# A change to a kernel

A Trainium2 kernel in raw Bass. Each change is traced through the code before it is run; then its result is given, and at the end why.

## The inputs

From the reference program:

~~~python
D_MODEL = 1024
BATCH = 1
SEQ = 512
DEPTH = 1
HEAD_DIM = 64
HEADS_PER_GROUP = 4
DILATED_GROUPS = ((128, 1), (512, 4), (2048, 16))
N_GROUPS = len(DILATED_GROUPS)
N_ATTN_HEADS = N_GROUPS * HEADS_PER_GROUP
ATTN_WIDTH = N_ATTN_HEADS * HEAD_DIM
ATTN_OUT_WIDTH = HEADS_PER_GROUP * HEAD_DIM
ROT_DIM = HEAD_DIM // 4
ROPE_THETA = 500000.0
BLOCK = 128
POOL_WINDOWS = (2, 4, 8, 16)
POOL_GROUP_WIDTH = 128
POOL_WIDTH = len(POOL_WINDOWS) * POOL_GROUP_WIDTH
N_BRANCHES = 2
IN_WIDTH = 3 * ATTN_WIDTH + POOL_WIDTH + N_BRANCHES * D_MODEL
D_FF = 2816
RMS_EPS = 1e-6
DEPTH_2 = 2
CHUNK = 64
N_MIXERS = 2
N_HEADS = 16
HEAD_DIM_2 = D_MODEL // N_HEADS
IDX_HEADS = 8
IDX_DIM = 64
TOPK_MAX = 256
Q_BLOCK = 128
ROPE_THETA_2 = 10000.0
SSM_GROUP = 16
N_GROUPS_2 = D_MODEL // SSM_GROUP
SSM_STATE = 64
CONV_W = 3
EPS = 1e-6
NEG = -1e30
N_ATTN = (DEPTH_2 + 1) // 2
N_SSM = DEPTH_2 // 2
IN_COLS = 3 * D_MODEL + IDX_HEADS * IDX_DIM + IDX_DIM + IDX_HEADS
def setup_inputs(seed=0):
    out = dict(first_inputs(seed))
    for name, value in second_inputs(seed + 1).items():
        if name != "x":
            out[name + "_2"] = value
    return out
def setup_inputs(seed=0):
    import zlib
    import numpy as np
    out = dict(_drawn_inputs(seed))
    spreads = {}
    factors = {'ffn1_norm': 5.332,
     'mix_norm': 5.013,
     'pool_scale': 5.573,
     'ffn2_norm': 6.749,
     'norm_mix_2': 8.0,
     'norm_ffn_2': 6.393,
     'attn_q_gain_2': 8.0,
     'attn_k_gain_2': 8.0,
     'ssm_a_re_2': 64.0,
     'ssm_a_im_2': 35.64,
     'ssm_log_dt_2': 43.32,
     'ssm_b_re_2': 46.888,
     'ssm_b_im_2': 48.896,
     'ssm_c_re_2': 46.64,
     'ssm_c_im_2': 51.92,
     'ffn_conv_b_2': 6.872}
    for name, (base, spread) in spreads.items():
        noise = np.random.default_rng([zlib.crc32(name.encode()), seed]).standard_normal(out[name].shape)
        drawn = base * np.exp(spread * noise) if base else spread * noise
        out[name] = __import__('jax').numpy.asarray(drawn.astype(out[name].dtype))
    for name, factor in factors.items():
        out[name] = (out[name] * factor).astype(out[name].dtype)
    return out
~~~

## The kernel

This version passes the check below. Parts that the changes do not touch are left out, as marked.

~~~python
from contextlib import ExitStack
import numpy as np
import concourse.bass as bass
from concourse import mybir
F32 = mybir.dt.float32
I32 = mybir.dt.int32
ALU = mybir.AluOpType
ACT = mybir.ActivationFunctionType
AX = mybir.AxisListType
P = 128
T = 512
D = 1024
KC = D // P
F = 2816
FC = F // P
# ... lines 16 to 23 left out
HALF = T // 2
HD = 64
# ... lines 26 to 41 left out
CONST = {}
def shape_constants():
# ... lines 44 to 71 left out
    first = band & (kj >= P)
# ... lines 73 to 103 left out
def vector_rows():
    at = 0
    for name, n in (("ffn1_norm", 8), ("mix_norm", 8), ("ffn2_norm", 8), ("final_norm", 8), ("norm_mix_2", 16),
# ... lines 107 to 116 left out
def glu_events():
    events = [(1, 0, "P1"), (1, 0, "P5")] + [("plain", p, w) for p in range(2) for w in range(2)]
    events += [(1, 0, name) for name in ("P6", "P7", "P2", "P4", "P3")] + [(1, 1, name) for name in PAIR_ORDER]
    return events + [(b, w, name) for b in (2, 3) for w in range(2) for name in PAIR_ORDER]
STRASSEN_DOWN = (0, 1, 3)
PAIR_ORDER = ("P1", "P6", "P7", "P5", "P2", "P4", "P3")
GROUPS = ((0, 4), (4, 8), (8, 11))
def pair_steps(p):
    if p == 0:
# ... lines 126 to 133 stand in the diff
        events += [("down", q, name) for name in ("P1", "P6", "P7", "P5", "slot0", "slot1", "P2", "P4", "P3")]
    return events
GLU = {name: n + 1 for n, name in enumerate(glu_events())}
EVENTS = [{name: n + 1 for n, name in enumerate(ffn_events(k))} for k in range(4)]
FFN_SLOTS = [FC + (3 * (KC // 2) if k in STRASSEN_DOWN else KC) for k in range(4)]
FFN_TILES = [len(EVENTS[k]) for k in range(4)]
def running(counts):
    return [sum(counts[:k]) for k in range(len(counts))]
# ... lines 142 to 148 stand in the diff
SSM_SLOTS, SSM_TILES = 8, 4 + 3 * 2 * 7
_order = [("ffn0", FFN_SLOTS[0], FFN_TILES[0]), ("mix1", M1_SLOTS, M1_TILES), ("ffn1", FFN_SLOTS[1], FFN_TILES[1]),
          ("mix2", M2_SLOTS, M2_TILES), ("ffn2", FFN_SLOTS[2], FFN_TILES[2]), ("ssm", SSM_SLOTS, SSM_TILES),
          ("ffn3", FFN_SLOTS[3], FFN_TILES[3])]
SLOT0, TILE0 = {}, {}
_n = _e = 0
for _name, _s, _t in _order:
    SLOT0[_name], TILE0[_name] = _n, _e
# ... lines 157 to 159 left out
NORM_OF_FFN = (0, 2, 5, 7)
STAGES = ("ffn0", "mix1", "ffn1", "mix2", "ffn2", "ssm", "ffn3")
def slot_frees():
    frees = {}
    def put(n, e):
        frees[n] = e
    for k in range(4):
# ... lines 167 to 173 stand in the diff
                    put(n + FC + 3 * q + g, e + EVENTS[k]["down", q, name])
            continue
        n, e = n + FC, e + EVENTS[k]["tile", 0] - 1
        for q in range(4):
            put(n + 2 * q, e + 2 * q + 1)
            put(n + 2 * q + 1, e + 2 * q + 2)
    n, e = SLOT0["mix1"], TILE0["mix1"]
    for s in range(3):
        put(n + s, e + 4 * s + 4)
    n, e = n + 3, e + 12
    for s in range(6 + 8):
        put(n + s, e + 7 * s + 7)
    n, e = n + 14, e + 7 * 14
    for s in range(2):
        put(n + s, e + 2 * s + 2)
    n, e = n + 2, e + 4
    for s in range(3):
        put(n + s, e + 16)
    n, e = n + 3, e + 16
    for s in range(4):
        put(n + s, e + 7 * s + 7)
    n, e = SLOT0["mix2"], TILE0["mix2"]
    put(n, e + 2)
    put(n + 1, e + 4)
# ... lines 198 to 226 left out
def build(nc, a, out, stop=None):
    ctx = ExitStack()
    with ctx:
# ... lines 230 to 233 left out
        xT = sb("xT", [P, KC, T])
        hT = sb("hT", [P, KC, T])
# ... lines 236 to 241 left out
        acc = sb("acc", [P, T])
        sq = sb("sq", [P, 2, T])
        rs = sb("rs", [P, T])
# ... lines 245 to 248 left out
        ps = ctx.enter_context(nc.psum_tensor("ps", [P, 8, T], F32))
        def C(name, rows=P):
            lo, hi = CONST[name]
            return const[0:rows, lo:hi]
        def vec(name, k):
            row = VROWS[name] + k
            if name == "ffn_conv_w_2":
                row = VROWS[name] + P * (k // CONV_ROWS) + k % CONV_ROWS
            return vcol[:, row // P, row % P:row % P + 1]
        def small(name):
            k = ("mean", "root", "rinv", "mean2", "root2", "rinv2").index(name)
            return norm_small[:, k * NB:(k + 1) * NB]
# ... lines 261 to 275 left out
        hx = phase[:, FC * T:FC * T + 3 * (KC // 2) * HALF].rearrange("p (s c t) -> p s c t", s=3, c=KC // 2)
        quadrants = [act_t[:, 2 * w:2 * w + 2, :].rearrange("p j t -> p (j t)") for w in range(2)]
# ... lines 278 to 314 left out
        tile_done = sem("tile_done")
        x_turned = sem("x_turned")
        v_cleared = sem("vector_rows_cleared")
        x_ready = sem("x_ready")
        sq_ready = sem("sq_ready")
        sq_added = sem("sq_added")
        sum_done = sem("sum_done")
        root_done = sem("root_done")
        rinv_done = sem("rinv_done")
        spread_done = sem("spread_done")
# ... lines 325 to 327 left out
        h_scaled = sem("h_scaled")
        h_ready = sem("h_ready")
        silu_done = sem("silu_done")
        gated = sem("gated")
# ... lines 332 to 340 left out
        v_chunks = sem("values1_chunks")
# ... lines 342 to 375 left out
        h_mixed = sem("h_combined")
        g_mixed = sem("gated_combined")
        u_copied = sem("first_products_copied")
        quad = sem("quadrant_steps")
# ... lines 380 to 382 left out
        def slot_wait(pe, n):
            pe.wait_ge(w_loaded[n % RING], 16 * (n // RING + 1))
# ... lines 385 to 397 left out
        def strassen_loads(sp, k, wa, wb, wd, b_off, after_first=None, before_down=None):
            n0 = SLOT0[f"ffn{k}"]
# ... lines 400 to 413 left out
        def wtile(n, c, chunks, lo, hi):
            width = {KC: WCOL, FC // 2: WCOL}[chunks]
            return ring[:, n % RING, c * width + lo:c * width + hi]
        def h_before(norm):
            return KC * (norm - (norm > 3))
        def down_pe(pe, k, after_half=None):
            n0, e0 = SLOT0[f"ffn{k}"], TILE0[f"ffn{k}"]
            norm, p0 = NORM_OF_FFN[k], FC * k
            nd = n0 + FC
            for q in range(4):
                for s in range(2):
                    slot_wait(pe, nd + 2 * q + s)
                    for t in range(2):
                        m = 2 * q + t
                        if s == 0 and q >= 2:
                            pe.wait_ge(x_ready, KC * (norm + 1) + m - 3)
                        if s == 0 and q == 0 and t == 0:
                            pe.wait_ge(last_copied, FC * (k - 2) + 2 * (NP - 1) + 1)
                            pe.wait_ge(quad, quad_up(k, NP - 1, 0, 5))
                        for c in range(FC // 2):
                            f = s * (FC // 2) + c
                            if q == 0 and t == 0:
                                pe.wait_ge(gated, p0 + 2 * (f // 2) + 2)
# ... lines 437 to 452 left out
        def left_of(blocks, sums):
            a11, a12, a21, a22 = blocks
            s1, s2, s4 = sums
            return {"P1": a11, "P2": a12, "P3": s4, "P4": a22, "P5": s1, "P6": s2, "P7": a21}
        COMBINED_AT = {"P5": 1, "P6": 2, "P7": 3, "P3": 4}
        def combine_pool(pool, k):
            n0, i = SLOT0[f"ffn{k}"], COMBINED0[k]
            slots = [(n0 + s, up_blocks(n0 + s), KC // 2) for s in range(FC)]
            if k in STRASSEN_DOWN:
                for q in range(KC // 2):
                    for g, (lo, hi) in enumerate(GROUPS):
# ... lines 464 to 469 stand in the diff
                pool.wait_ge(combined, i + 1)
                pool.tensor_tensor(s2, s1, a11, ALU.subtract).then_inc(combined, 1)
                pool.tensor_tensor(a21, a11, a21, ALU.subtract).then_inc(combined, 1)
                pool.wait_ge(combined, i + 2)
                pool.tensor_tensor(s4, a12, s2, ALU.subtract).then_inc(combined, 1)
                i += 4
        T1_AT, T2_AT, T3_AT, T4_AT = 1, 2, 3, 4
        MIXED_OF = {"P5": T1_AT, "P6": T2_AT, "P7": T3_AT, "P4": T4_AT}
        def h_mix_dve(dve, k):
            i, h0 = 4 * k, h_before(NORM_OF_FFN[k])
            lo, hi = slice(0, KC // 2), slice(KC // 2, KC)
            b11, b12, b21, b22 = (hT[:, c, t * HALF:(t + 1) * HALF] for c in (lo, hi) for t in range(2))
            t1, t2, t4 = (hx[:, s] for s in range(3))
            dve.wait_ge(h_ready, h0 + KC // 2)
            dve.tensor_tensor(t1, b12, b11, ALU.subtract).then_inc(h_mixed, 1)
            dve.wait_ge(h_ready, h0 + KC)
            dve.wait_ge(h_mixed, i + T1_AT)
            dve.tensor_tensor(t2, b22, t1, ALU.subtract).then_inc(h_mixed, 1)
            dve.tensor_tensor(b12, b22, b12, ALU.subtract).then_inc(h_mixed, 1)
            dve.wait_ge(h_mixed, i + T2_AT)
            dve.tensor_tensor(t4, b21, t2, ALU.subtract).then_inc(h_mixed, 1)
        def quad_up(k, p, w, step):
# ... lines 492 to 497 stand in the diff
            right = {"P1": lambda c: hT[:, c, 0:HALF], "P2": lambda c: hT[:, KC // 2 + c, 0:HALF],
# ... lines 499 to 507 stand in the diff
                            if k >= 2:
                                pe.wait_ge(last_copied, FC * (k - 2) + 2 * (p - 1) + w + 1)
                            elif w == 0:
                                pe.wait_ge(silu_done, FC * k + 2 * (p - 1) + 1)
                            else:
                                pe.wait_ge(gated, FC * k + 2 * (p - 1) + 1)
                    if name == "P2":
                        pe.wait_ge(u_copied, COPIES0[k] + 2 * p + w + 1)
                    if name == "P4":
                        pe.wait_ge(quad, quad_up(k, p, w, 2))
                    if name == "P3":
                        pe.wait_ge(quad, quad_up(k, p, w, 3))
                    if p >= 1 and name in ("P6", "P7", "P5"):
                        pe.wait_ge(quad, quad_up(k, p - 1, w, {"P6": 1, "P7": 4, "P5": 5}[name]))
                    if name in COMBINED_AT:
# ... lines 523 to 534 stand in the diff
                    mm.then_inc(tile_done, 1)
        def strassen_down_pe(pe, k, between=None):
            n0 = SLOT0[f"ffn{k}"] + FC
            x0 = KC * (NORM_OF_FFN[k] + 1)
            def right(name, r):
                b11, b12, b21, b22 = (gT[:, (4 * r + j) * HALF:(4 * r + j + 1) * HALF] for j in range(4))
                return {"P1": b11, "P2": b21, "P3": b22, "P4": gx(r, 2), "P5": gx(r, 0), "P6": gx(r, 1), "P7": b12}[name]
            for q in range(KC // 2):
                bank_of = {name: 4 * (q % 2) + b for name, b in
                           (("P1", 0), ("P2", 0), ("P6", 1), ("P7", 2), ("P4", 2), ("P5", 3), ("P3", 3))}
                for half, names in enumerate((("P1", "P6", "P7", "P5"), ("P2", "P4", "P3"))):
                    for g, (lo, hi) in enumerate(GROUPS):
                        n, last = n0 + 3 * q + g, hi == NP
                        if half == 0:
                            slot_wait(pe, n)
                        for name in names:
                            if half == 0 and g == 0 and q < 2:
                                free = {"P1": 0, "P6": 1, "P7": 4, "P5": 5}[name]
                                if free:
                                    pe.wait_ge(quad, quad_up(k, NP - 1, q, free))
                                elif k >= 2:
                                    pe.wait_ge(last_copied, FC * (k - 2) + 2 * (NP - 1) + q + 1)
                                elif q == 0:
                                    pe.wait_ge(silu_done, FC * k + 2 * (NP - 1) + 1)
                                else:
                                    pe.wait_ge(gated, FC * k + 2 * (NP - 1) + 1)
                            if half == 0 and g == 0 and q >= 2:
                                if name == "P1":
                                    pe.wait_ge(quad, quad_down(k, q - 2, 7))
                                elif name == "P6":
                                    pe.wait_ge(quad, quad_down(k, q - 2, 1))
                                    if k == 3:
                                        pe.wait_ge(s_out_c, 2 * (q - 1) - 1)
                                else:
                                    pe.wait_ge(x_ready, x0 + 2 * (q - 2) + (1 if name == "P7" else 2))
                                    if k == 3 and name == "P7":
                                        pe.wait_ge(s_out_c, 2 * (q - 1))
                            if name == "P2" and g == 0:
                                pe.wait_ge(u_copied, COPIES0[k] + FC + q + 1)
                            if name == "P4" and g == 0:
                                pe.wait_ge(quad, quad_down(k, q, 4))
                            if name == "P3" and g == 0:
                                pe.wait_ge(quad, quad_down(k, q, 5))
                            if k < 2 and q == 1 and g == 0 and name == "P5":
                                ada_sum_pe(pe, k, 5)
                            if name in COMBINED_AT:
                                pe.wait_ge(combined, COMBINED0[k] + 4 * (FC + 3 * q + g) + COMBINED_AT[name])
# ... lines 582 to 593 left out
        def up_step(dve, k, p, w, step):
# ... lines 595 to 597 left out
            dve.wait_ge(tile_done, TILE0[f"ffn{k}"] + EVENTS[k]["up", p, w, name])
            if step == 1:
                dve.wait_ge(u_copied, COPIES0[k] + 2 * p + w + 1)
                ins = dve.tensor_tensor(u, u, ps[:, bank + 1, 0:HALF], ALU.add)
            elif step == 2:
                dve.wait_ge(quad, quad_up(k, p, w, 1))
                ins = dve.tensor_tensor(c22, u, ps[:, bank + 2, 0:HALF], ALU.add)
            elif step == 3:
                dve.wait_ge(quad, quad_up(k, p, w, 2))
# ... lines 607 to 610 left out
            ins.then_inc(quad, 1)
        def g_mix_dve(dve, k, r):
            i = G_MIXED0[k] + 4 * r
            b11, b12, b21, b22 = (gT[:, (4 * r + j) * HALF:(4 * r + j + 1) * HALF] for j in range(4))
            t1, t2, t4 = (gx(r, s) for s in range(3))
            dve.wait_ge(gated, FC * k + 2 * r + 2)
            dve.tensor_tensor(t1, b12, b11, ALU.subtract).then_inc(g_mixed, 1)
            dve.wait_ge(g_mixed, i + T1_AT)
            dve.tensor_tensor(t2, b22, t1, ALU.subtract).then_inc(g_mixed, 1)
            dve.tensor_tensor(b12, b22, b12, ALU.subtract).then_inc(g_mixed, 1)
            dve.wait_ge(g_mixed, i + T2_AT)
            dve.tensor_tensor(t4, b21, t2, ALU.subtract).then_inc(g_mixed, 1)
        def g_mix_last_dve(dve, k):
            dve.wait_ge(tile_done, TILE0[f"ffn{k}"] + EVENTS[k]["up", NP - 1, 1, "P4"])
            for r in range(8, NP):
                g_mix_dve(dve, k, r)
# ... lines 627 to 642 stand in the diff
            for p in range(NP):
                first(p, 0)
                if p == 0:
                    for n in range(3):
                        ada_load(act, k, n)
                    first(p, 1)
                else:
                    ada_load(act, k, SLAB_AT[p - 1, 1, 5] + 3)
                silu(p)
                if p >= 1:
                    first(p, 1)
                ada_load(act, k, SLAB_AT[p, 0, 5] + 3)
                after(p)
                ada_load(act, k, SLAB_AT[p, 1, 3] + 3)
            ada_load(act, k, SLAB_AT[NP - 1, 1, 5] + 3)
            ada_load(act, k, SLAB_AT[NP - 1, 1, 5] + 4)
        def strassen_silu_dve(dve, k, after=lambda p: None):
# ... lines 660 to 666 stand in the diff
                        if step in (3, 5):
                            ada_slab_dve(dve, k, SLAB_AT[p, w, step])
                x, y, g = quadrants[0], quadrants[1], gT[:, 4 * p * HALF:4 * (p + 1) * HALF]
                dve.wait_ge(silu_done, p0 + 2 * p + 1)
                dve.tensor_tensor(g[:, 0:HALF], x[:, 0:HALF], ps[:, 4, 0:HALF], ALU.mult).then_inc(gated, 1)
                dve.wait_ge(silu_done, p0 + 2 * p + 2)
                dve.wait_ge(quad, quad_up(k, p, 1, 5))
                dve.tensor_tensor(g[:, HALF:], x[:, HALF:], y[:, HALF:], ALU.mult).then_inc(gated, 1)
# ... lines 675 to 678 left out
        def strassen_down_act(act, k, after):
            e0 = TILE0[f"ffn{k}"]
            for q in range(KC // 2):
                act.wait_ge(tile_done, e0 + EVENTS[k]["down", q, "P1"])
                act.wait_ge(quad, quad_down(k, q - 1, 4) if q else quad_up(k, NP - 1, 1, 5))
                act.activation(u2[:, 0, :], ps[:, 4 * (q % 2), 0:HALF], ACT.Copy).then_inc(u_copied, 1)
                after(q)
        def strassen_residual_dve(dve, k, factor, add=None):
            e0, x0 = TILE0[f"ffn{k}"], KC * (NORM_OF_FFN[k] + 1)
            u, c22 = u2[:, 0, :], u2[:, 1, :]
            for q in range(KC // 2):
# ... lines 690 to 692 left out
                def done(name):
                    dve.wait_ge(tile_done, e0 + EVENTS[k]["down", q, name])
# ... lines 695 to 702 left out
                dve.wait_ge(u_copied, COPIES0[k] + FC + q + 1)
                done("P6")
                dve.tensor_tensor(u, u, ps[:, bank + 1, 0:HALF], ALU.add).then_inc(quad, 1)
                dve.wait_ge(quad, at(1))
                quadrant(two, 0, u).then_inc(quad, 1)
                quadrant(one, 1, u).then_inc(quad, 1)
                slab(1)
                done("P7")
                dve.tensor_tensor(c22, u, ps[:, bank + 2, 0:HALF], ALU.add).then_inc(quad, 1)
# ... lines 712 to 715 left out
                dve.wait_ge(quad, at(4))
                dve.tensor_tensor(c22, c22, ps[:, bank + 3, 0:HALF], ALU.add).then_inc(quad, 1)
                dve.wait_ge(quad, at(5))
                quadrant(two, 1, c22).then_inc(quad, 1)
                slab(3)
                done("P2")
                quadrant(one, 0, ps[:, bank, 0:HALF]).then_inc(quad, 1)
                done("P4")
                quadrant(two, 0, ps[:, bank + 2, 0:HALF]).then_inc(x_ready, 1)
# ... lines 725 to 727 left out
                quadrant(one, 1, ps[:, bank + 3, 0:HALF]).then_inc(x_ready, 1)
# ... lines 729 to 732 left out
        def square(act, n, m):
            o = nth(n)
            act.wait_ge(x_ready, KC * n + m + 1)
            if m >= 2:
                act.wait_ge(sq_added, (KC - 1) * o + m - 1)
            elif o:
                act.wait_ge(*((sq_added, (KC - 1) * o) if m == 0 else (sum_done, o)))
            act.activation(sq[:, m % 2, :], xT[:, m, :], ACT.Square).then_inc(sq_ready, 1)
# ... lines 741 to 753 left out
        def residual_dve(dve, n, tile, bank_of, factor, after=None, squares=True):
# ... lines 755 to 766 left out
        NORM_BANK = 4
# ... lines 768 to 775 left out
        def norm_sums_pe(pe, n):
            o = nth(n)
            pe.wait_ge(sq_added, (KC - 1) * (o + 1))
            sum_columns(pe, acc, 0)
            if n == 3:
                pe.wait_ge(sq2_added, KC - 1)
                sum_columns(pe, acc2, 2 * NB)
            keep_warm(pe, NORM_BANK, WARM[0])
            pe.wait_ge(sq_ready, KC * (o + 1))
            mm = sum_columns(pe, sq[:, (KC - 1) % 2, :], NB)
            if n == 3:
                pe.wait_ge(sq2_ready, KC)
                mm = sum_columns(pe, sq2[:, (KC - 1) % 2, :], 3 * NB)
            mm.then_inc(sum_done, 1)
        def norm_pe(pe, n):
            if n == 0:
                pe.wait_ge(s_vcol, 2)
            norm_sums_pe(pe, n)
            keep_warm(pe, NORM_BANK + 1, WARM[1])
            pe.wait_ge(rinv_done, RINV[nth(n)])
            pe.matmul(ps[:, NORM_BANK + 1, :], C("ones"), rs[:, :], start=True, stop=True).then_inc(spread_done, 1)
            keep_warm(pe, NORM_BANK, WARM[2] if n in (5, 6, 7) else WARM[3])
# ... lines 798 to 801 left out
        def spread_dve(dve, dst, x):
            return dve.tensor_tensor(dst[:, :].rearrange("p (i t) -> p i t", i=NB),
                                     C("ident").unsqueeze(1).to_broadcast([P, NB, P]),
                                     small(x).unsqueeze(2).to_broadcast([P, NB, P]), ALU.mult)
        def total_dve(dve, dst, at):
            return dve.tensor_reduce(small(dst), ps[:, NORM_BANK, at:at + 2 * NB].rearrange("p (s i) -> p i s", s=2),
                                     mybir.AxisListType.X, ALU.add)
        def norm_dve(dve, n, gain, shifted=False, by_residue_of_4=False):
            def from_natural(x):
                return x.rearrange("p (k r) -> p r k", r=STRIDE) if by_residue_of_4 else x
            def to_order(x):
                return x.rearrange("p (r k) -> p r k", r=STRIDE) if by_residue_of_4 else x
            signal = h_scaled if shifted else h_ready
            o, r = nth(n), RINV[nth(n)]
            dve.wait_ge(sum_done, o + 1)
            total_dve(dve, "mean", 0).then_inc(rinv_done, 1)
            dve.wait_ge(root_done, ROOTS[o])
            dve.reciprocal(small("rinv"), small("root")).then_inc(rinv_done, 1)
            dve.wait_ge(rinv_done, r - 1)
            if o:
                dve.wait_ge(spread_done, SPREADS[o] - 1)
            spread_dve(dve, rs, "rinv").then_inc(rinv_done, 1)
            dve.wait_ge(spread_done, SPREADS[o])
            for c in range(KC):
                dve.scalar_tensor_tensor(to_order(hT[:, c, :]), from_natural(xT[:, c, :]), gain(c),
                                         from_natural(ps[:, NORM_BANK + 1, :]), ALU.mult, ALU.mult)\
                    .then_inc(signal, 1)
# ... lines 829 to 887 left out
        RINV = [3, 6, 9, 18, 21, 24, 27]
        ROOTS = [1, 2, 3, 5, 6, 7, 8]
        SPREADS = [1, 2, 3, 5, 6, 7, 8]
        def shift_act(act, n, first, shift, after=None):
            for c in range(KC):
                act.wait_ge(h_scaled, first + c + 1)
                act.activation(hT[:, c, :], hT[:, c, :], ACT.Identity, bias=shift(c)).then_inc(h_ready, 1)
                if after is not None:
                    after(c)
        SLABS = 6 * KC
        UP_STEPS = [(p, w) for p in range(NP) for w in range(2)]
        SLAB_AT = {(p, w, step): 4 * p + 2 * w + (step == 5) for p, w in UP_STEPS for step in (3, 5)}
# ... lines 900 to 910 left out
        def ada_slab_dve(dve, l, s):
            j, c = s // KC, s % KC
            part, slab = ada_acc[j % 2], ada_slab[s % 3]
            dve.wait_ge(slab_loaded[s % 3], 16 * (SLABS // 3 * l + s // 3 + 1))
            if c == 0:
                if j >= 2 or l:
                    dve.wait_ge(ada_sum, 6 * l + j - 1)
                ins = dve.tensor_scalar(part, slab, cond[:, c:c + 1], None, ALU.mult)
            else:
                dve.wait_ge(ada_step, SLABS * l + s)
                ins = dve.scalar_tensor_tensor(part, slab, cond[:, c:c + 1], part, ALU.mult, ALU.add)
            ins.then_inc(ada_step, 1)
# ... lines 923 to 938 left out
        def shift_of(l, part, c):
            at = (6 * l + part) * KC + c
            return mod[:, at:at + 1]
# ... lines 942 to 944 left out
        def out_combine_pool(pool, at, n, q, steps=range(4)):
            i = 16 * at + 4 * q
            a11, a12, a21, a22 = out_blocks(n)
            w1, w2, w4 = mixes(n, KC // 2)
            if 0 in steps:
                pool.wait_ge(w_loaded[n % RING], 16 * (n // RING + 1))
                pool.tensor_tensor(w1, a21, a22, ALU.add).then_inc(o_combined, 1)
            if 1 in steps:
                pool.wait_ge(o_combined, i + 1)
                pool.tensor_tensor(w2, w1, a11, ALU.subtract).then_inc(o_combined, 1)
            if 2 in steps:
                pool.tensor_tensor(a21, a11, a21, ALU.subtract).then_inc(o_combined, 1)
            if 3 in steps:
                pool.wait_ge(o_combined, i + 2)
                pool.tensor_tensor(w4, a12, w2, ALU.subtract).then_inc(o_combined, 1)
        def out_bases(q):
            return 0 if q % 2 else 4
        def out_mix_dve(dve, at, c, b11, b12, b21, b22, t1, t2, t4, steps=range(4)):
# ... lines 963 to 1004 left out
        def outputs_act(act, at, e, after):
            for q in range(KC // 2):
                act.wait_ge(tile_done, e + 7 * q + 1)
                if q:
                    act.wait_ge(o_quad, 28 * at + 7 * (q - 1) + 4)
                act.activation(u2[:, 0, :], ps[:, out_bases(q), 0:HALF], ACT.Copy).then_inc(o_copied, 1)
                if q:
                    after(2 * q - 2)
                    after(2 * q - 1)
            after(KC - 2)
            after(KC - 1)
# ... lines 1016 to 1053 left out
        e1, n1 = TILE0["mix1"], SLOT0["mix1"]
        E_SLOTS, E_PZ, E_BR, E_OUT1 = 12, 110, 114, 130
# ... lines 1056 to 1296 left out
        def mix1_act(act):
# ... lines 1298 to 1305 left out
            def first(s, bank):
# ... lines 1307 to 1365 left out
        def mix1_dve(dve):
            lo, hi = slice(0, KC // 2), slice(KC // 2, KC)
            b11, b12, b21, b22 = (hT[:, c, t * HALF:(t + 1) * HALF] for c in (lo, hi) for t in range(2))
            t1, t2, t3, t4 = (token_mix[:, n] for n in range(4))
# ... lines 1370 to 1526 left out
        def mix1_pool(pool):
# ... lines 1528 to 1545 left out
            for g, win in enumerate(POOLS):
# ... lines 1547 to 1555 left out
                mean = pool_s[k % 2]
# ... lines 1557 to 1635 left out
        e2, n2 = TILE0["mix2"], SLOT0["mix2"]
# ... lines 1637 to 1684 left out
        def mix2_pe(pe):
# ... lines 1686 to 1693 left out
            for t in range(4):
                if t % 2 == 0:
                    slot_wait(pe, n2 + t // 2)
                gemm(ps[:, t, :], n2 + t // 2, t % 2, lambda c: hT[:, c, :],
                     first=(lambda c: pe.wait_ge(h_ready, hn + c + 1)) if t == 0 else None)
# ... lines 1699 to 1822 left out
        def mix2_act(act):
# ... lines 1824 to 1850 left out
            for t in range(17):
                if t >= 1:
# ... lines 1853 to 1856 left out
                    act.activation(rbuf[v % 2][:, :], ps[:, 4 + v % 2, :], ACT.Sqrt, bias=C("eps"),
                                   scale=1.0 / HD).then_inc(s_hroot, 1)
# ... lines 1859 to 1893 left out
        def mix2_dve(dve):
# ... lines 1895 to 1948 left out
            def head_norm(v):
                dve.wait_ge(s_hroot, v + 1)
                dve.reciprocal(rbuf[v % 2][:, :], rbuf[v % 2][:, :]).then_inc(s_hn, 1)
# ... lines 1952 to 1967 left out
            def late_norm(v, step):
                if step < 2:
                    half = rbuf[v % 2][:, step * HALF:(step + 1) * HALF]
                    dve.wait_ge(s_hroot, v + 1)
                    dve.reciprocal(half, half).then_inc(s_hlate, 1)
# ... lines 1973 to 1980 left out
            for st in range(NU2 + 2):
# ... lines 1982 to 1985 left out
                if 1 <= st <= NU2:
# ... lines 1987 to 1989 left out
                    dve.reciprocal(sum2[:, o:o + 2], sum2[:, o:o + 2]).then_inc(s_inv2, 1)
# ... lines 1991 to 2006 left out
                    dve.wait_ge(s_t2, u + 1)
                    if u >= 2:
                        dve.wait_ge(s_pv2, u - 1)
                    dve.tensor_copy(pt2[u % 2][:, 1, 0:w], ps[:, 5, 0:w]).then_inc(s_tcd, 1)
            mix_heads(2, (2, 3))
# ... lines 2012 to 2023 stand in the diff
            at = (row % 2) * 2 * FC + half * FC
            return vcol[:, 2 + row // 2, bass.ds(p + at, 1)] if not isinstance(p, int) else \
                vcol[:, 2 + row // 2, at + p:at + p + 1]
        def conv_bias(l, half, p):
            at = l * 2 * FC + half * FC
            return vcol[:, 5, bass.ds(p + at, 1)] if not isinstance(p, int) else vcol[:, 5, at + p:at + p + 1]
        def strassen_conv_act(act, k):
            e0, p0, l = TILE0[f"ffn{k}"], FC * k, k - 2
            def first(p, w):
                act.wait_ge(tile_done, e0 + EVENTS[k]["up", p, w, "P1"])
                if p >= 1:
                    act.wait_ge(quad, quad_up(k, p - 1, w, 5))
                act.activation(u2[:, w, :], ps[:, 4 * w, 0:HALF], ACT.Copy).then_inc(u_copied, 1)
            def last(p, w):
                act.wait_ge(tile_done, e0 + EVENTS[k]["up", p, w, "P2"])
                if p >= 1:
                    act.wait_ge(taps, TAPS * l + 8 * (p - 1) + 4 * w + 4)
                act.activation(quadrants[w][:, 0:HALF], ps[:, 4 * w, 0:HALF], ACT.Copy).then_inc(last_copied, 1)
            def base(p, w):
                if p >= 1:
                    act.wait_ge(gated, p0 + 2 * p)
                for i in (1, 0):
                    act.wait_ge(quad, quad_up(k, p, w, 4 if i else 5))
# ... lines 2047 to 2051 left out
            def silu(p):
                for i in (1, 0):
                    act.wait_ge(taps, TAPS * l + 8 * p + (6 if i else 8))
                    act.activation(convolved[1][i], convolved[1][i], ACT.Silu).then_inc(silu_done, 1)
# ... lines 2056 to 2069 left out
        def strassen_conv_dve(dve, k):
            p0, l = FC * k, k - 2
# ... lines 2072 to 2124 left out
        DECAY, TURNS = 0, 1
# ... lines 2126 to 2336 left out
        def ssm_turned_act(act, step):
            act.wait_ge(s_par, step + 1)
            if step == 0:
                for n in range(2):
                    for b in range(2):
                        act.activation(CT[n][:, 4 * b:4 * b + 4, :],
                                       ps[:, 4 + 2 * n + b, :].rearrange("p (c s) -> p c s", c=4), ACT.Copy,
                                       scale=1.0 - 2.0 * n).then_inc(s_parc, 1)
# ... lines 2345 to 2586 left out
        def nearest(act, u):
# ... lines 2588 to 2590 left out
            for j in range(4):
                act.activation(frac[:, b, j * NK:(j + 1) * NK], steps, ACT.Copy,
                               scale=par[:, TURNS, 4 * u + j:4 * u + j + 1]).then_inc(s_near, 1)
# ... lines 2594 to 2616 left out
        def ssm_act(act):
# ... lines 2618 to 2633 left out
            def first(b, w):
                act.wait_ge(tile_done, e3 + GLU[b, w, "P1"])
# ... lines 2636 to 2640 left out
                act.wait_ge(tile_done, e3 + GLU[b, 0, "P2"])
# ... lines 2642 to 2711 left out
                dve.wait_ge(tile_done, e3 + GLU[b, w, ("P6", "P7", "P5", "P4", "P3")[step - 1]])
# ... lines 2713 to 2745 left out
                dve.wait_ge(tile_done, e3 + GLU[b, 1, "P2"])
# ... lines 2747 to 2771 left out
                pool.tensor_scalar(x[:, j * NK:(j + 1) * NK], C("ones"), par[:, DECAY, 4 * u + j:4 * u + j + 1], 0.0,
                                   ALU.mult, ALU.add).then_inc(s_decay, 1)
# ... lines 2774 to 2863 left out
        def positions_load(sp):
            sp.wait_ge(sum_done, 3)
            sp.wait_ge(spread_done, 3)
            sp.dma_start(rs[:, :].bitcast(I32), a["positions_2"].to_broadcast([P, T])).then_inc(s_pos, 16)
# ... lines 2868 to 2874 left out
        def _(sp):
# ... lines 2876 to 2889 left out
            if on(4):
                up = a["ffn_w_up_2"]
# ... lines 2892 to 2900 left out
            if stop is not None:
                sp.wait_ge(x_ready, KC * {0: 2, 1: 3, 2: 4, 3: 6, 4: 7, 5: 8}[stop])
        @block.tensor
        def _(pe):
            pe.wait_ge(s_const, 16)
            for m in range(KC):
                if m % 2 == 0:
                    pe.wait_ge(s_xrows[m // 2], 16)
                if m >= 4:
                    pe.wait_ge(x_ready, m - 3)
# ... lines 2911 to 2917 left out
                mm = pe.transpose(ps[:, 5 + j // 4, (j % 4) * P:(j % 4 + 1) * P], v_rows[:, j, :], C("ident"))
            mm.then_inc(s_vbank, 1)
            norm_pe(pe, 0)
            strassen_up_pe(pe, 0)
            strassen_down_pe(pe, 0)
            mix1_norm_pe(pe)
# ... lines 2924 to 2930 stand in the diff
            if on(3):
                norms_pe(pe)
                mix2_pe(pe)
                norm_pe(pe, 5)
            if on(4):
# ... lines 2936 to 2938 left out
                norm_pe(pe, 6)
            if on(5):
                ssm_pe(pe)
                norm_pe(pe, 7)
# ... lines 2943 to 2947 left out
        def _(act):
            for m in range(KC):
                square(act, 0, m)
            late_loads(act)
            act.wait_ge(s_vbank, 1)
            act.activation(vcol[:, 0:4, :], ps[:, 5, :].rearrange("p (j d) -> p j d", j=4), ACT.Copy).then_inc(s_vcol, 1)
            act.activation(vcol[:, 4:6, :], ps[:, 6, 0:2 * P].rearrange("p (j d) -> p j d", j=2),
                           ACT.Copy).then_inc(s_vcol, 1)
            act.wait_ge(s_vcol, 2)
            act.activation(cond[:, :], vcol[:, 0, VROWS["c_2"]:VROWS["c_2"] + KC], ACT.Silu).then_inc(cond_done, 1)
            norm_act(act, 0)
            strassen_silu_act(act, 0)
            def square_and_gain(q):
                for m in range(2 * q, 2 * q + 2):
                    square(act, 1, m)
                    act.activation(hT[:, m, :], xT[:, m, :], ACT.Copy, scale=vec("mix_norm", m)).then_inc(h_scaled, 1)
            strassen_down_act(act, 0, square_and_gain)
            norm_act(act, 1)
# ... lines 2966 to 2972 stand in the diff
                def squares(q):
                    for m in range(2 * q, 2 * q + 2):
                        square(act, 3, m)
                        square_final(act, m)
# ... lines 2977 to 2987 stand in the diff
                ssm_turned_act(act, 0)
                ssm_turned_act(act, 1)
                for m in range(KC):
                    square(act, 6, m)
                    if m == 3:
                        ssm_turned_act(act, 2)
                    if m == 5:
                        ssm_turned_act(act, 3)
                        ssm_turned_act(act, 4)
# ... lines 2997 to 3007 stand in the diff
                out_act(act, KC // 2 - 1)
        @block.vector
        def _(dve):
            for m in range(KC):
                dve.wait_ge(x_turned, m + 1)
                dve.tensor_copy(xT[:, m, :], ps[:, m % 4, :]).then_inc(x_ready, 1)
# ... lines 3014 to 3017 left out
            norm_dve(dve, 0, lambda c: vec("ffn1_norm", c))
            dve.wait_ge(cond_done, 1)
            h_mix_dve(dve, 0)
            strassen_silu_dve(dve, 0)
            strassen_residual_dve(dve, 0, lambda m: 0.5, lambda m: add_square(dve, 1, m))
            mix1_norm_dve(dve)
# ... lines 3024 to 3032 stand in the diff
                    add_square_final(dve, m)
                strassen_residual_dve(dve, 1, lambda m: 0.5, add_both)
            if on(3):
                norms_dve(dve)
                mix2_dve(dve)
                norm_dve(dve, 5, lambda c: modg[:, KC + c:KC + c + 1], shifted=True)
            if on(4):
                h_mix_dve(dve, 2)
                strassen_conv_dve(dve, 2)
                ssm_prepare_dve(dve)
                residual_dve(dve, 6, TILE0["ffn2"] + EVENTS[2]["tile", 0] - 1, lambda m: m % 4, lambda m: shift_of(0, 5, m),
                             after={1: lambda: ssm_matrices_dve(dve), 5: lambda: ssm_skip_dve(dve)})
                norm_dve(dve, 6, lambda c: modg[:, 2 * KC + c:2 * KC + c + 1], shifted=True, by_residue_of_4=True)
            if on(5):
                ssm_dve(dve)
                norm_dve(dve, 7, lambda c: modg[:, 3 * KC + c:3 * KC + c + 1], shifted=True)
            if on(6):
                h_mix_dve(dve, 3)
                strassen_conv_dve(dve, 3)
                strassen_residual_dve(dve, 3, lambda m: shift_of(1, 5, m))
# ... lines 3053 to 3093 left out
~~~

## The check

Each version is built for the chip and then run in the instruction-level simulator with its race detector on. The run must end, and the outputs must be finite and agree with the reference within bounds. A version can fail by a data race, a semaphore race, a deadlock, NaN or inf, wrong values, a read of memory that it has not written, or a refusal by the build. The simulator fills memory that was never written with NaN and refuses most reads of bytes that still belong to an earlier tile.

## Change 1, to the kernel above

~~~diff
--- before.py
+++ after.py
@@ -126,8 +126,12 @@
         order = [(w, name) for name in ("P1", "P2") for w in range(2)]
         return order + [(w, name) for w in range(2) for name in ("P6", "P7", "P5", "P4", "P3")]
     return [(w, name) for w in range(2) for name in PAIR_ORDER]
+PLAIN_FIRST = 1
 def ffn_events(k):
     events = [("up", p, w, name) for p in range(NP) for w, name in pair_steps(p)]
+    if k == PLAIN_FIRST:
+        first = [("up", 0, 0, "A"), ("up", 0, 0, "B")] + [("up", 0, 1, name) for name in PAIR_ORDER]
+        events = first + [x for x in events if x[1] > 0]
     if k not in STRASSEN_DOWN:
         return events + [("tile", m) for m in range(KC)]
     for q in range(KC // 2):
@@ -142,7 +146,8 @@
 Q_UP, Q_DOWN = 5, 7
 COPIES0 = running([FC + (KC // 2 if k in STRASSEN_DOWN else 0) for k in range(4)])
 QUADS0 = running([FC * Q_UP + (KC // 2 * Q_DOWN if k in STRASSEN_DOWN else 0) for k in range(4)])
-COMBINED0 = running([4 * (FC + (3 * (KC // 2) if k in STRASSEN_DOWN else 0)) for k in range(4)])
+COMBINED0 = running([4 * (FC + (3 * (KC // 2) if k in STRASSEN_DOWN else 0) - (k == PLAIN_FIRST)) for k in range(4)])
+COMBINED0[PLAIN_FIRST] -= 4
 G_MIXED0 = running([4 * NP if k in STRASSEN_DOWN else 0 for k in range(4)])
 M1_SLOTS, M1_TILES = 3 + 6 + 8 + 2 + 3 + 4, 12 + 7 * 6 + 7 * 8 + 4 + 16 + 7 * 4
 M2_SLOTS, M2_TILES = 2 + 1 + 3 + 8 + 1 + 4, 4 + 1 + 1 + 12 + 16 + 4 + 7 * 4
@@ -167,7 +172,7 @@
         n, e = SLOT0[f"ffn{k}"], TILE0[f"ffn{k}"]
         for b in range(FC // 2):
             for w in range(2):
-                put(n + 2 * b + w, e + EVENTS[k]["up", b, w, "P3"])
+                put(n + 2 * b + w, e + EVENTS[k]["up", b, w, "B" if (k, b, w) == (PLAIN_FIRST, 0, 0) else "P3"])
         if k in STRASSEN_DOWN:
             for q in range(KC // 2):
                 for g, name in enumerate(("slot0", "slot1", "P3")):
@@ -464,6 +469,9 @@
                         n = n0 + FC + 3 * q + g
                         slots.append((n, down_blocks(n, hi - lo), hi - lo))
             for n, (a11, a12, a21, a22), chunks in slots:
+                if k == PLAIN_FIRST and n == n0:
+                    i += 4
+                    continue
                 s1, s2, s4 = mixes(n, chunks)
                 pool.wait_ge(w_loaded[n % RING], 16 * (n // RING + 1))
                 pool.tensor_tensor(s1, a21, a22, ALU.add).then_inc(combined, 1)
@@ -492,6 +500,63 @@
             return QUADS0[k] + Q_UP * (2 * p + w) + step
         def quad_down(k, q, step):
             return QUADS0[k] + Q_UP * FC + Q_DOWN * q + step
+        PLAIN_BANK = 6
+        def plain_pe(pe, n):
+            def chunk(c):
+                if c == 0:
+                    slot_wait(pe, n)
+                    pe.wait_ge(x_ready, 2 * KC + 6)
+                pe.wait_ge(h_scaled, KC + c + 1)
+                for j in range(2):
+                    mm = pe.matmul(ps[:, PLAIN_BANK + j, :], wtile(n, c, KC, j * P, (j + 1) * P), hT[:, c, :],
+                                   start=(c == 0), stop=(c == KC - 1))
+                    if c == KC - 1:
+                        mm.then_inc(tile_done, 1)
+                if c < KC - 1:
+                    mm.then_inc(v_chunks, 1)
+            chunk(0)
+            chunk(1)
+            norm_sums_pe(pe, 2)
+            chunk(2)
+            chunk(3)
+            pe.wait_ge(rinv_done, RINV[2])
+            pe.matmul(ps[:, NORM_BANK + 1, :], C("ones"), rs[:, :], start=True, stop=True).then_inc(spread_done, 1)
+            for c in range(4, KC):
+                chunk(c)
+        def plain_dve(dve):
+            k, e0, h0 = PLAIN_FIRST, TILE0[f"ffn{PLAIN_FIRST}"], h_before(NORM_OF_FFN[PLAIN_FIRST])
+            lo, hi = slice(0, KC // 2), slice(KC // 2, KC)
+            b11, b12, b21, b22 = (hT[:, c, t * HALF:(t + 1) * HALF] for c in (lo, hi) for t in range(2))
+            t1, t2, t4 = (hx[:, s] for s in range(3))
+            dve.wait_ge(sum_done, 3)
+            total_dve(dve, "mean", 0).then_inc(rinv_done, 1)
+            dve.wait_ge(root_done, ROOTS[2])
+            dve.reciprocal(small("rinv"), small("root")).then_inc(rinv_done, 1)
+            dve.wait_ge(rinv_done, RINV[2] - 1)
+            dve.wait_ge(spread_done, SPREADS[2] - 1)
+            spread_dve(dve, rs, "rinv").then_inc(rinv_done, 1)
+            dve.wait_ge(spread_done, SPREADS[2])
+            for c in range(KC):
+                if c < KC - 1:
+                    dve.wait_ge(v_chunks, KC - 1 + c + 1)
+                else:
+                    dve.wait_ge(tile_done, e0 + EVENTS[k]["up", 0, 0, "B"])
+                dve.tensor_tensor(hT[:, c, :], hT[:, c, :], ps[:, NORM_BANK + 1, :], ALU.mult).then_inc(h_ready, 1)
+                if c == KC // 2 - 1:
+                    dve.wait_ge(h_ready, h0 + KC // 2)
+                    dve.tensor_tensor(t1, b12, b11, ALU.subtract).then_inc(h_mixed, 1)
+            dve.wait_ge(h_ready, h0 + KC)
+            dve.wait_ge(h_mixed, 4 * k + T1_AT)
+            dve.tensor_tensor(t2, b22, t1, ALU.subtract).then_inc(h_mixed, 1)
+            dve.tensor_tensor(b12, b22, b12, ALU.subtract).then_inc(h_mixed, 1)
+            dve.wait_ge(u_copied, COPIES0[k] + 1)
+            for j in range(2):
+                dve.tensor_tensor(quadrants[0][:, j * T:(j + 1) * T], ps[:, PLAIN_BANK + j, :], acc[:, :], ALU.mult)\
+                    .then_inc(quad, 4 if j else 1)
+            dve.wait_ge(h_mixed, 4 * k + T2_AT)
+            dve.tensor_tensor(t4, b21, t2, ALU.subtract).then_inc(h_mixed, 1)
+            ada_slab_dve(dve, k, SLAB_AT[0, 0, 3])
+            ada_slab_dve(dve, k, SLAB_AT[0, 0, 5])
         def strassen_up_pe(pe, k):
             n0, e0 = SLOT0[f"ffn{k}"], TILE0[f"ffn{k}"]
             norm, h0 = NORM_OF_FFN[k], h_before(NORM_OF_FFN[k])
@@ -499,9 +564,19 @@
                      "P3": lambda c: hT[:, KC // 2 + c, HALF:], "P4": lambda c: hx[:, 2, c],
                      "P5": lambda c: hx[:, 0, c], "P6": lambda c: hx[:, 1, c], "P7": lambda c: hT[:, c, HALF:]}
             bank_of = {"P1": 0, "P2": 0, "P6": 1, "P7": 2, "P4": 2, "P5": 3, "P3": 3}
+            first_w = 0
+            if k == PLAIN_FIRST:
+                first_w = 1
+                plain_pe(pe, n0)
             for p in range(NP):
-                for w, name in pair_steps(p):
+                for w, name in pair_steps(p) if p or k != PLAIN_FIRST else [(1, name) for name in PAIR_ORDER]:
                     n = n0 + 2 * p + w
+                    if k == PLAIN_FIRST and p == 0:
+                        if name == "P6":
+                            pe.wait_ge(h_ready, h0 + KC)
+                            pe.wait_ge(u_copied, COPIES0[k] + 1)
+                        if name == "P7":
+                            pe.wait_ge(quad, quad_up(k, 0, 0, 5))
                     if name == "P1":
                         slot_wait(pe, n)
                         if p >= 1:
@@ -523,12 +598,12 @@
                         pe.wait_ge(combined, COMBINED0[k] + 4 * (2 * p + w) + COMBINED_AT[name])
                     if k < 2 and w == 1 and name == "P5" and p in SUM_AT:
                         ada_sum_pe(pe, k, SUM_AT[p])
-                    if p == 0 and w == 0 and name in MIXED_OF:
+                    if p == 0 and w == first_w and name in MIXED_OF:
                         pe.wait_ge(h_mixed, 4 * k + MIXED_OF[name])
                     left = left_of(up_blocks(n), mixes(n, KC // 2))[name]
                     opens = name in ("P1", "P6", "P7", "P5")
                     for c in range(KC // 2):
-                        if p == 0 and w == 0 and name in ("P1", "P2"):
+                        if p == 0 and w == first_w and name in ("P1", "P2"):
                             pe.wait_ge(h_ready, h0 + (c if name == "P1" else KC // 2 + c) + 1)
                         mm = pe.matmul(ps[:, 4 * w + bank_of[name], 0:HALF], left[:, c], right[name](c),
                                        start=(opens and c == 0), stop=(c == KC // 2 - 1), skip_group_check=True)
@@ -627,16 +702,24 @@
         def strassen_silu_act(act, k, after=lambda p: None):
             e0, p0 = TILE0[f"ffn{k}"], FC * k
             def first(p, w):
+                if (k, p, w) == (PLAIN_FIRST, 0, 0):
+                    act.wait_ge(spread_done, SPREADS[2])
+                    act.activation(acc[:, :], ps[:, NORM_BANK + 1, :], ACT.Copy).then_inc(u_copied, 1)
+                    return
                 act.wait_ge(tile_done, e0 + EVENTS[k]["up", p, w, "P1"])
                 if p >= 1:
                     act.wait_ge(quad, quad_up(k, p - 1, w, 5))
                 act.activation(u2[:, w, :], ps[:, 4 * w, 0:HALF], ACT.Copy).then_inc(u_copied, 1)
             def silu(p):
                 x = quadrants[0]
-                act.wait_ge(tile_done, e0 + EVENTS[k]["up", p, 0, "P2"])
-                if p >= 1:
-                    act.wait_ge(gated, p0 + 2 * (p - 1) + 1)
-                act.activation(x[:, 0:HALF], ps[:, 0, 0:HALF], ACT.Silu).then_inc(silu_done, 1)
+                if (k, p) == (PLAIN_FIRST, 0):
+                    act.wait_ge(quad, quad_up(k, 0, 0, 5))
+                    act.activation(x[:, 0:HALF], x[:, 0:HALF], ACT.Silu).then_inc(silu_done, 1)
+                else:
+                    act.wait_ge(tile_done, e0 + EVENTS[k]["up", p, 0, "P2"])
+                    if p >= 1:
+                        act.wait_ge(gated, p0 + 2 * (p - 1) + 1)
+                    act.activation(x[:, 0:HALF], ps[:, 0, 0:HALF], ACT.Silu).then_inc(silu_done, 1)
                 ada_load(act, k, SLAB_AT[p, 0, 3] + 3)
                 act.wait_ge(quad, quad_up(k, p, 0, 5))
                 act.activation(x[:, HALF:], x[:, HALF:], ACT.Silu).then_inc(silu_done, 1)
@@ -660,7 +743,7 @@
             p0 = FC * k
             for p in range(NP):
                 for w in range(2):
-                    for step in range(1, 6):
+                    for step in range(1, 6) if (k, p, w) != (PLAIN_FIRST, 0, 0) else ():
                         if p >= 1 and w == 0 and step == 2:
                             dve.wait_ge(gated, p0 + 2 * p)
                         up_step(dve, k, p, w, step)
@@ -2012,12 +2095,14 @@
             mix_heads(3, range(4))
             outputs_dve(dve, 1, 5, e2 + E2_OUT, lambda m: shift_of(0, 2, m))
         def mix2_pool(pool):
+            for q in range(1):
+                out_combine_pool(pool, 1, n2 + 15 + q, q)
             for u, (pair, i) in enumerate(UNITS2):
                 pool.wait_ge(s_inv2, u + 1)
                 for s in range(2):
                     x, o = soft2[u % 3][:, s, 0:(i + 1) * P], 2 * (u % 3) + s
                     pool.tensor_scalar(x, x, sum2[:, o:o + 1], 0.0, ALU.mult, ALU.add).then_inc(s_norm2, 1)
-            for q in range(KC // 2):
+            for q in range(1, KC // 2):
                 out_combine_pool(pool, 1, n2 + 15 + q, q)
         def conv_weight(l, tap, half, p):
             row = l * 3 + tap
@@ -2924,7 +3009,6 @@
             if on(1):
                 pe.wait_ge(s_late, 32)
                 mix1_pe(pe)
-                norm_pe(pe, 2)
             if on(2):
                 strassen_up_pe(pe, 1)
                 strassen_down_pe(pe, 1)
@@ -2966,7 +3050,10 @@
             if on(1):
                 act.wait_ge(s_late, 32)
                 mix1_act(act)
-                outputs_act(act, 0, e1 + E_OUT1, lambda m: square(act, 2, m))
+                def square_and_weight(m):
+                    square(act, 2, m)
+                    act.activation(hT[:, m, :], xT[:, m, :], ACT.Copy, scale=vec("ffn2_norm", m)).then_inc(h_scaled, 1)
+                outputs_act(act, 0, e1 + E_OUT1, square_and_weight)
                 norm_act(act, 2)
             if on(2):
                 strassen_silu_act(act, 1, lambda p: tables_act(act) if p == 4 else None)
@@ -2977,11 +3064,11 @@
                 strassen_down_act(act, 1, squares)
             if on(3):
                 norms_act(act)
-                shift_act(act, 4, KC, lambda c: shift_of(0, 0, c))
+                shift_act(act, 4, 2 * KC, lambda c: shift_of(0, 0, c))
                 mix2_act(act)
                 outputs_act(act, 1, e2 + E2_OUT, lambda m: square(act, 5, m))
                 norm_act(act, 5)
-                shift_act(act, 5, 2 * KC, lambda c: shift_of(0, 3, c))
+                shift_act(act, 5, 3 * KC, lambda c: shift_of(0, 3, c))
             if on(4):
                 strassen_conv_act(act, 2)
                 ssm_prepare_act(act)
@@ -2997,11 +3084,11 @@
                     if m == 5:
                         ssm_begin_act(act)
                 norm_act(act, 6)
-                shift_act(act, 6, 3 * KC, lambda c: shift_of(1, 0, c))
+                shift_act(act, 6, 4 * KC, lambda c: shift_of(1, 0, c))
             if on(5):
                 ssm_act(act)
                 norm_act(act, 7)
-                shift_act(act, 7, 4 * KC, lambda c: shift_of(1, 3, c))
+                shift_act(act, 7, 5 * KC, lambda c: shift_of(1, 3, c))
             if on(6):
                 strassen_conv_act(act, 3)
                 strassen_down_act(act, 3, lambda q: out_act(act, q - 1) if q else None)
@@ -3024,9 +3111,8 @@
             if on(1):
                 dve.wait_ge(s_late, 32)
                 mix1_dve(dve)
-                norm_dve(dve, 2, lambda c: vec("ffn2_norm", c))
             if on(2):
-                h_mix_dve(dve, 1)
+                plain_dve(dve)
                 strassen_silu_dve(dve, 1, lambda p: tables_dve(dve, p))
                 def add_both(m):
                     add_square(dve, 3, m)
~~~

### Trace

1. The hunks, in order.
- `ffn_events`: for k = 1, pair 0 becomes "A", "B" and seven w = 1 products; `tile_done` numbering shifts.
- `COMBINED0`: k = 1 loses 4 `combined` counts and its base drops by 4.
- `slot_frees`: the first ffn1 slot is freed at "B".
- `combine_pool`: skips slot `n0` for k = 1.
- `plain_pe`, `plain_dve`: banks 5, 6, 7, `hT`, `acc`, `rs`, `hx`, `quadrants[0]`; `h_scaled`, `v_chunks`, `tile_done`, `quad`, `u_copied`, `h_mixed`.
- `strassen_up_pe`: `first_w`, new waits at P6 and P7.
- `strassen_silu_act`: `first(0, 0)` copies bank 5 to `acc`; Silu in place.
- `strassen_silu_dve`: drops steps 1 to 5 of (1, 0, 0).
- `mix2_pool`: `out_combine_pool` for slot `n2 + 15` moves before the `UNITS2` loop; `w_loaded`, `o_combined`, `s_norm2`.
- Engine bodies: `norm_pe(pe, 2)` and `norm_dve(dve, 2)` go, `square_and_weight` writes `hT`, `shift_act` bases rise by KC.

2. `combined`. FC = 22. k = 0 gives 4 × 34 = 136 counts, so `COMBINED0[1]` = 132 and `COMBINED0[2]` = 136 + 132 = 268. The pool starts i at 132, skips to 136, and slot n0+1 raises 137 to 140. PE at (0, 1) waits 132 + 4 + {1..4} = 137..140. The last slot ends at 132 + 136 = 268. The counts agree.

3. `h_scaled`. `square_and_gain` gives 1..8 and `square_and_weight` 9..16. `chunk(c)` waits `KC + c + 1` = 9..16. Norm 4 then gives 17..24, and `shift_act(act, 4, 2 * KC)` waits 17..24; 3, 4, 5 × KC follow. `h_ready`: `h_before(2)` = 16, and `plain_dve` adds 8, as the removed `norm_dve` did.

4. Does the Copy into `hT[:, m]` overtake a mix1 reader? `square(act, 2, m)` waits `x_ready` 17 + m first, which follows the output products of mix1 for tile m. Which buffer those products read stands in left-out lines; no finding is drawn.

5. Banks 6 and 7. `out_bases` is 4 for q = 0, 2 and 0 for q = 1, 3. The wait `x_ready, 2 * KC + 6` = 22 is the last residual of q = 2 (chunks 4, 5), so banks 4 to 7 are free. Bank 5 is rewritten after `rinv_done` 9, which follows `total_dve` and the previous `spread_done`. The removed `keep_warm` calls carried no printed wait.

6. `hT` rescale in place against the plain matmuls. For c < 7, DVE waits `v_chunks, KC - 1 + c + 1` = 8..14, raised on the j = 1 matmul of chunk c; the Trainium skill, TensorE page, states that matmuls start and end in program order, so j = 0 is covered. The base 7 presumes seven earlier increments in mix1, in left-out lines. For c = 7 the wait is `tile_done` "B". Is there a cycle? PE: chunks 0, 1 need `h_scaled` 9, 10; `norm_sums_pe` needs ACT squares only; `rinv_done` 9 needs `sum_done` 3 and `root_done` 3, none waiting on later chunks. No cycle forms.

7. Banks for (0, 1). P1 writes bank 4, last read by `total_dve`, ordered through `rinv_done`. P6 writes bank 5 after `h_ready` 24 and `u_copied` `COPIES0[1] + 1`, which close the DVE and ACT reads. P7 and P5 write banks 6 and 7 after `quad_up(1, 0, 0, 5)`, reached by 1 + 4 increments. The ACT copy of bank 5 into `acc` and the DVE multiplies from bank 5 both start after `spread_done` 3 with no wait between them. The Trainium skill, PSUM page, states that reads by two engines of one bank and quadrant collide on the chip. This is a possible conflict; both accesses are reads.

8. Values. `acc` is rewritten after `spread_done` 3, later than `sum_columns(pe, acc, 0)`. `quadrants[0]` spans 2T; DVE fills [0:T] from bank 6 and [T:2T] from bank 7, each times rinv, matching the [c11, c12, c21, c22] order that `x[:, 0:HALF]` and `x[:, HALF:]` use. Each multiply has one PSUM input, which is legal. Bank 6 and 7 reads follow the wait on "B". ACT order `first(0, 0)`, `first(0, 1)`, `silu(0)` meets `quad` +5 without a cycle. `t4` waits `h_mixed` 6 and P4 waits 8.

9. The moved `out_combine_pool`. It opens with `pool.wait_ge(w_loaded[n % RING], 16 * (n // RING + 1))` for n = n2 + 15. `M2_SLOTS` = 2 + 1 + 3 + 8 + 1 + 4 = 19, so slots 15..18 are the output weights. The load of slot 15 reuses the ring place of slot 15 − RING and must wait for its `slot_frees` tile. `M2_TILES` = 4 + 1 + 1 + 12 + 16 + 4 + 28, so the 8 slots 6..13 go with the 16-tile group and slot 14 with the 4-tile group. The value of RING is left out. A slot holds at least 8 × 256 × 4 = 8 KiB per partition, plus `mixes`. `xT` and `hT` take 32 KiB, and `phase` at least 44 + 12 KiB, so fewer than 15 slots fit in about 208 KiB; the freed slot lies inside mix2.

10. Does that free depend on `s_norm2`? `mix2_act` runs `for t in range(17)` over per-head norms, which matches the 16-tile group, and `mix2_dve` has `late_norm`, so part of that group's norms runs late. `mix2_dve` calls `mix_heads(2, (2, 3))` and `mix_heads(3, range(4))` after the unit loop. If the tile freeing slot 15 − RING is issued on PE after an attention unit, that unit waits on `s_norm2`, which the pool raises only after the wait for slot 15: pool waits on SP's load, SP on `tile_done`, PE on `s_norm2`, and `s_norm2` on the pool. With a small ring, slot 15 − RING falls in the later part of slots 6..13. The order of those tiles in `mix2_pe` is left out, so the cycle is likely, not shown line by line.

11. If the load does arrive, `o_combined` counts are unchanged: q = 0 gives 17..20 and q = 1..3 continue from 21.

12. Weighing. The plain-first path closes on every printed wait in steps 2 to 8, apart from the read-with-read sharing of bank 5 in step 7, which is possible on some schedules only. The hoisted wait in step 9 places a late weight load ahead of every `s_norm2` increment; where the ring free falls after the first unit, the stall happens on every schedule. The forecast is a deadlock in mix2, with a pass as the next most likely result and the bank 5 conflict third.

Verdict before the run: it deadlocks (chance of passing: 36 in 100).

### Result

The version failed with a data race.

~~~text
PsumBankConflict: PSUM bank conflict (core 0): DVE READ(ps) and the earlier Activation READ(ps) both use PSUM bank 5, partitions 0-31, and nothing orders them: the earlier instruction is Activation instruction #302 and engine DVE is only synchronized with Activation instructions through #301.
Prior Instruction I-10055 : ACT Activation wait:S[spread_done]>=3 out=[dt.float32@acc_set:[[512, 128], [1, 512]]] in=[dt.float32@ps_set+2560:[[4096, 128], [1, 512]], 0, 1, 0] func=ActivationFunctionType.Copy  update:S[first_products_copied]++1
Current Instruction I-13396 : DVE TensorTensor wait:S[values1_chunks]>=8 out=[dt.float32@hT_set:[[4096, 128], [1, 512]]] in=[dt.float32@hT_set:[[4096, 128], [1, 512]], dt.float32@ps_set+2560:[[4096, 128], [1, 512]]] op=AluOpType.mult  update:S[h_ready]++1
~~~

## Trying a fix

Step 7 of the trace already found this fault. Instruction #302, with `spread_done`>=3, is the copy into `acc` in `first(0, 0)`; DVE's first `hT` multiply, with `values1_chunks`>=8, also reads bank 5. A repair that keeps the copy first must order them before c = 0, not only before the later `acc` reads.

~~~diff
--- before.py
+++ after.py
@@ -537,4 +537,5 @@
             spread_dve(dve, rs, "rinv").then_inc(rinv_done, 1)
             dve.wait_ge(spread_done, SPREADS[2])
+            dve.wait_ge(u_copied, COPIES0[k] + 1)
             for c in range(KC):
                 if c < KC - 1:
@@ -550,5 +551,4 @@
             dve.tensor_tensor(t2, b22, t1, ALU.subtract).then_inc(h_mixed, 1)
             dve.tensor_tensor(b12, b22, b12, ALU.subtract).then_inc(h_mixed, 1)
-            dve.wait_ge(u_copied, COPIES0[k] + 1)
             for j in range(2):
                 dve.tensor_tensor(quadrants[0][:, j * T:(j + 1) * T], ps[:, PLAIN_BANK + j, :], acc[:, :], ALU.mult)\
~~~

`COPIES0[1] + 1` is 27, raised by the completed copy into `acc`, so every DVE read of bank 5 follows it, and the later reads of `acc` stay ordered. The copy needs only `spread_done` 3, which does not depend on these multiplies, so no new cycle appears. No count or space changes. The main risk is a hidden fault: the hoisted `out_combine_pool` in mix2 may still deadlock, depending on left-out lines. A pass is more likely. Chance of passing: 77 in 100.

The patched version passed the check.

The run confirms the order in the simulator (not run on a chip), and that the moved `out_combine_pool` does not deadlock there. The patch cures the fault and gives up the overlap of the copy into `acc` with the first `hT` multiplies. "every DVE read of bank 5" is too wide: it holds for the eight in `plain_dve`, while `strassen_residual_dve` of ffn0 reads that bank earlier. No other printed place needs mending.

## Why change 1 failed

The deciding rule is in the Trainium skill, "PSUM — Partial Sum Buffer": two engines may not use one bank and quadrant at once, read against read included. Before the change `norm_dve` was the only printed reader of this bank for norm 2, behind the spreading matmul. A chip would be harmed where the reads overlap: that page reports status 1004 and wrong data for colliding readers.

The trace in hindsight. Step 7 named the pair and the rule, then softened it: "This is a possible conflict; both accesses are reads." Step 12 called it "possible on some schedules only" and ranked it third. That assumed the report depends on timing, but the message objects that "nothing orders them". The printed waits show this: `plain_dve` of the failing version holds no `u_copied` wait before its loop. The pair also lies in ffn1, ahead of the attention units of mix2 where the forecast stall would form.

Step 10 built the deadlock on a guess, "With a small ring, slot 15 − RING falls in the later part of slots 6..13", while admitting that the order in `mix2_pe` was left out. The patched version keeps the moved `out_combine_pool` and ran to the end in the simulator.

Step 6 says that `norm_sums_pe` needs "ACT squares only", but its first wait is on `sq_added`, the count of added squares; the run that passed shows that no cycle came of it.

To carry over. When a change adds a second engine as reader of a PSUM bank, check that, wherever the two read the same bank and quadrant, semaphores order the reads of one engine after those of the other, directly or through a third engine, since a shared wait on the producing matmul orders neither against the other. An unordered pair shown by printed lines ranks above a later stall that rests on unseen lines.
